# A change to a kernel

A Trainium2 kernel in raw Bass. Each change is traced through the code before it is run; then its result is given, and at the end why.

## The inputs

From the reference program:

~~~python
D_MODEL = 1024
BATCH = 1
SEQ = 1024
DEPTH = 1
HEAD_DIM = 64
GDN_HEADS = 6
GDN_DIM = GDN_HEADS * HEAD_DIM
GDN_CONV = 4
GDN_CHUNK = 64
NSA_HEADS = 6
NSA_KV_HEADS = 2
NSA_GROUP = NSA_HEADS // NSA_KV_HEADS
NSA_DIM = NSA_HEADS * HEAD_DIM
NSA_KV_DIM = NSA_KV_HEADS * HEAD_DIM
CMP_STRIDE = 16
CMP_LEN = 2 * CMP_STRIDE
SEL_BLOCK = 64
SEL_TOPK = 8
WINDOW = 512
Q_BLOCK = 128
CONV_CH = 256
CONV_WIDTH = 31
MIX_DIM = GDN_DIM + NSA_DIM + CONV_CH
D_FF = 2816
FFN_CONV = 3
ROPE_THETA = 10000.0
EPS = 1e-6
NEG = -1e30
FORCE = 1e4
SPLIT_SIZES = (GDN_DIM, GDN_DIM, GDN_DIM, GDN_DIM, GDN_HEADS, GDN_HEADS,
               NSA_DIM, NSA_KV_DIM, NSA_KV_DIM, NSA_KV_DIM, NSA_KV_DIM, NSA_KV_DIM, NSA_KV_DIM,
               3 * NSA_HEADS, 2 * CONV_CH)
IN_DIM = sum(SPLIT_SIZES)
kernel_name = "hybrid_gdn_nsa_conformer_block"
_drawn_inputs = setup_inputs
def setup_inputs(seed: int = 0) -> dict:
    key = jax.random.key(seed)
    ks = jax.random.split(key, 26)
    f32 = jnp.float32
    nrm = lambda k, shape, sc: jax.random.normal(k, shape, f32) * sc
    gain = lambda k, n: 1.0 + 0.05 * jax.random.normal(k, (DEPTH, n), f32)
    dt = jnp.exp(jax.random.uniform(ks[10], (DEPTH, GDN_HEADS), f32, math.log(1e-3), math.log(1e-1)))
    return {
        "x": jax.random.normal(ks[0], (BATCH, SEQ, D_MODEL), f32),
        "positions": (jnp.arange(SEQ, dtype=jnp.int32)[None, :]
                      + jax.random.randint(ks[1], (BATCH, 1), 0, SEQ, dtype=jnp.int32)),
        "norm_mix_pre": gain(ks[2], D_MODEL),
        "norm_mix_post": gain(ks[3], D_MODEL),
        "norm_ffn_pre": gain(ks[4], D_MODEL),
        "norm_ffn_post": gain(ks[5], D_MODEL),
        "w_in": nrm(ks[6], (DEPTH, D_MODEL, IN_DIM), D_MODEL ** -0.5),
        "w_out": nrm(ks[7], (DEPTH, MIX_DIM, D_MODEL), MIX_DIM ** -0.5),
        "gdn_conv_w": nrm(ks[8], (DEPTH, GDN_CONV, 3 * GDN_DIM), GDN_CONV ** -0.5),
        "gdn_a_log": jnp.log(jax.random.uniform(ks[9], (DEPTH, GDN_HEADS), f32, 1.0, 16.0)),
        "gdn_dt_bias": dt + jnp.log(-jnp.expm1(-dt)),
        "gdn_norm_g": gain(ks[11], HEAD_DIM),
        "nsa_cmp_wk": nrm(ks[12], (DEPTH, CMP_LEN, HEAD_DIM, HEAD_DIM), (CMP_LEN * HEAD_DIM) ** -0.5),
        "nsa_cmp_wv": nrm(ks[13], (DEPTH, CMP_LEN, HEAD_DIM, HEAD_DIM), (CMP_LEN * HEAD_DIM) ** -0.5),
        "nsa_cmp_pe_k": nrm(ks[14], (DEPTH, CMP_LEN, HEAD_DIM), 0.02),
        "nsa_cmp_pe_v": nrm(ks[15], (DEPTH, CMP_LEN, HEAD_DIM), 0.02),
        "cc_dw_w": nrm(ks[16], (DEPTH, CONV_WIDTH, CONV_CH), CONV_WIDTH ** -0.5),
        "cc_dw_b": nrm(ks[17], (DEPTH, CONV_CH), 0.02),
        "cc_ln_g": gain(ks[18], CONV_CH),
        "cc_ln_b": nrm(ks[19], (DEPTH, CONV_CH), 0.02),
        "ffn_w_up": nrm(ks[20], (DEPTH, D_MODEL, 2 * D_FF), D_MODEL ** -0.5),
        "ffn_conv_w": nrm(ks[21], (DEPTH, FFN_CONV, 2 * D_FF), FFN_CONV ** -0.5),
        "ffn_w_down": nrm(ks[22], (DEPTH, D_FF, D_MODEL), D_FF ** -0.5),
    }
def setup_inputs(seed=0):
    import zlib
    import numpy as np
    out = dict(_drawn_inputs(seed))
    spreads = {}
    factors = {'nsa_cmp_pe_k': 22.322, 'nsa_cmp_pe_v': 4.584, 'cc_dw_b': 3.027, 'cc_ln_b': 5.28}
    for name, (base, spread) in spreads.items():
        noise = np.random.default_rng([zlib.crc32(name.encode()), seed]).standard_normal(out[name].shape)
        drawn = base * np.exp(spread * noise) if base else spread * noise
        out[name] = __import__('jax').numpy.asarray(drawn.astype(out[name].dtype))
    for name, factor in factors.items():
        out[name] = (out[name] * factor).astype(out[name].dtype)
    return out
~~~

## The kernel

This version passes the check below. Parts that the changes do not touch are left out, as marked.

~~~python
import math
from contextlib import ExitStack
import numpy as np
import concourse.bass as bass
from concourse import mybir
F32 = mybir.dt.float32
BF16 = mybir.dt.bfloat16
I32 = mybir.dt.int32
F32R = mybir.dt.float32r
ACT = mybir.ActivationFunctionType
ALU = mybir.AluOpType
AX = mybir.AxisListType
P = 128
S = 1024
D = 1024
NT = S // P
KD = D // P
HD = 64
# ... lines 19 to 22 left out
KV = 2
# ... lines 24 to 51 left out
PIECE_USE = [1 + PIECE_SEM[:n].count(c) for n, c in enumerate(PIECE_SEM)]
# ... lines 53 to 59 left out
class Regions:
    def __init__(self, arena):
        self.arena = arena
    def view(self, at, shape, dtype=F32):
        words = int(np.prod(shape)) // (2 if dtype == BF16 else 1)
        v = self.arena[:, at:at + words]
        if dtype != F32:
            v = v.bitcast(dtype)
        if len(shape) > 1:
            names = " ".join(f"d{i}" for i in range(len(shape)))
            v = v.rearrange(f"p ({names}) -> p {names}", **{f"d{i}": n for i, n in enumerate(shape)})
        return v
def bc(ap, dim, n):
    v = ap.unsqueeze(dim)
    shape = list(v.shape)
# ... lines 75 to 78 left out
        self.sem, self.n = sem, 0
# ... lines 80 to 124 left out
def ring(sizes, ends):
    at, places, after = 0, [], []
    for i, (n, r) in enumerate(sizes):
# ... lines 128 to 132 left out
        old = [k for k, p in enumerate(places) if p < at + n and at < p + sizes[k][0]]
# ... lines 134 to 137 left out
THREADS = {
# ... lines 139 to 146 left out
    "w": [("WO", c) for c in range(KD)],
# ... lines 148 to 162 left out
assert not any(list(left) for left in _next.values())
HT = NT // 2
LATE = {
    "n_ph": ("pcol_tp", 3),
    "n_cv": ("prow_zeroed", 1),
    "n_ou": ("pos_zeroed", 1),
    "qkv_st": ("prow_in", 224),
    "qk_in0": ("pos_in", 64),
    "kc_hi": ("rope_arg", 2),
    "kc_lo": ("pool_own", 4),
    "qk_in1": ("w_gate", 128),
    "wo_mm": ("cm_done", 18),
    "v_tp": ("h_tp", 8),
    "up_mm": ("tm_done", 16),
    "dn_mm": ("kT_done", 8),
    "dn_t": ("cc_tp", 8),
    "wo_hi": ("w_hi", 28),
    "w_sq": ("ssq", 16),
    "w_ln": ("rms", 8),
    "w_rs": ("tap0", 9),
    "v_sq": ("qkv_ready", 9),
    "v_ln": ("z_out", 3),
    "v_rs": ("kT_out", 8),
    "v_hi": ("h_hi", 8),
    "up_hi": ("w_hi", 36),
    "up_tap": ("tm_act", 16),
    "up_silu": ("cu_out", 4),
    "f_sq": ("ssq", 24),
    "f_ln": ("rms", 16),
    "f_rs": ("tap0", 17),
    "dn_hi": ("w_hi", 80),
    "ap_hi": ("rope_tab", 2),
    "ap_lo": ("rot", 40),
# ... lines 196 to 201 stand in the diff
    "wo_lo": ("w_lo", 28),
    "x1": ("h_lo", 8),
    "v_lo": ("rot", 32),
    "up_lo": ("w_lo", 33),
    "up_prod": ("ident_ready", 2),
    "dn_lo": ("w_lo", 77),
    "fin": ("h_lo", 16),
    "wo_st0": ("w_st0", 160),
# ... lines 210 to 215 stand in the diff
    "dn_st0": ("w_st0", 224),
# ... lines 217 to 224 stand in the diff
def build(nc, a, out, scratch, qkv_mid):
    ctx = ExitStack()
    with ctx:
        sem_names = {}
        def sem(name):
            if name not in sem_names:
                sem_names[name] = ctx.enter_context(nc.semaphore(name))
            return sem_names[name]
        def late(name, value=0):
            early, base = LATE[name]
            return sem(early), base + value
        arena_at = -(-nc.sbuf_base // 32) * 32
        arena = ctx.enter_context(nc.sbuf_tensor("arena", [P, 53200], F32))
        R = Regions(arena)
        def shaped(t, shape):
            names = " ".join(f"d{i}" for i in range(len(shape)))
            return t[:, :].rearrange(f"p ({names}) -> p {names}", **{f"d{i}": n for i, n in enumerate(shape)})
        def rounded(name, at, shape):
            return shaped(nc.alloc_sbuf_tensor_at(name, [P, math.prod(shape)], F32R, offset=arena_at + 4 * at), shape)
        def plain(name, at, shape):
            return shaped(nc.alloc_sbuf_tensor_at(name, [P, math.prod(shape)], F32, offset=arena_at + 4 * at), shape)
        psum = ctx.enter_context(nc.psum_tensor("psum", [P, 8, 512], F32))
        h_p = rounded("h_p", 0, [KD, S])
        h_q = rounded("h_q", 8192, [KD, S])
        x_in = [R.view(16384 + 1024 * s, [S]) for s in range(4)]
        x_hn = [plain(f"x_hn{s}", 40032 + 1024 * s, [S]) for s in range(2)]
        gmix = R.view(42080, [S])
        xsq = R.view(46176, [S])
        st_at = [20480 + 1024 * (n % 3) for n in range(22)] + [27648, 27648, 28160, 49760, 26624, 28160]
# ... lines 254 to 256 left out
        cm_w = [[rounded(f"cm_{x}{c}", w, [KD, P]) for x, w in zip("pq", cm_at[c])] for c in range(3)]
        kv_w = [[rounded(f"kv_{x}{c}", w, [2, 4 * P]) for x, w in zip("pq", kv_at[c])] for c in range(4)]
        q_w = [[rounded(f"qw_{x}{c}", w, [2, QCOLS]) for x, w in zip("pq", q_at[c])] for c in range(4)]
        kc_w = [rounded("kc_p", 27136, [KD, P]), rounded("kc_q", 43104, [KD, P])]
        vc_w = [rounded("vc_p", 24576, [KD, P]), rounded("vc_q", 25600, [KD, P])]
        y_qkv = [R.view(23552 + 1024 * c, [S]) for c in range(3)]
        def piece(n):
            kind, c = PIECES[n]
            if kind == "cm":
                return R.view(st_at[n], [KD, P]), cm_w[c % 3]
# ... lines 267 to 270 left out
            return R.view(st_at[n], [KD // 2, P]), [w[:, 4 * c:4 * c + 4] for w in (kc_w if kind == "kc" else vc_w)]
# ... lines 272 to 278 left out
        ks = [rounded(f"ks{s}", ks_at[s], [2 * KV, 2, HD]) for s in range(2)]
# ... lines 280 to 282 left out
        v_q = [rounded(f"v_q{kind}", w, [NT, KV * HD]) for kind, w in enumerate((39008, 28672))]
# ... lines 284 to 310 left out
        ident = small([P])
# ... lines 312 to 318 left out
        assert at[0] <= 53200 - 2 * HT * P
# ... lines 320 to 351 left out
        selb = small([KV, NSLC])
        selT = small([KV, P], BF16)
        wck = R.view(48224, [CLEN, HD])
        wcv = R.view(0, [CLEN, HD])
        m1 = [44128]
        def mix1(shape, dtype=F32):
            w = int(np.prod(shape)) // (2 if dtype == BF16 else 1)
            v_ = R.view(m1[0], shape, dtype)
            m1[0] += w
            return v_
        m2 = [42336]
        def mix2(shape, dtype=F32):
            w = int(np.prod(shape)) // (2 if dtype == BF16 else 1)
            v_ = R.view(m2[0], shape, dtype)
            m2[0] += w
            return v_
        Umask = mix1([CH])
        SL = mix1([P])
        strict = mix1([CH])
        Ucum = mix1([P])
        half_ones = [mix1([P]) for _ in range(2)]
        blk_of = mix1([S], BF16)
        cmask = mix1([NT, CH], BF16)
        nm = mix1([LEVELS, CH])
        up1 = mix1([CH])
        assert m1[0] <= 46176
        m1[0] = 8192
        ctok = R.view(46176, [NT, CCH])
# ... lines 380 to 386 stand in the diff
        kTn = mix1([3, P])
        kbT = mix1([3, P])
        qT = mix1([3, P])
        Drhs = mix1([GH, CH])
        DTc = mix1([GH, CH])
        DTs = mix1([GH, CH])
        LTc = mix1([GH, CH])
        sq = R.view(m1[0] - 2 * GDIM, [2 * GH, HD])
        Xc, Tc, MIc = Drhs, qg, kb
        Sbd = mix1([3, P])
        p_area = m1[0]
        p_size = 16384 - m1[0]
        p_at, p_after = ring([((key_blocks(t, kind)[1] - key_blocks(t, kind)[0]) * P, t >= 4) for t, kind, _ in GROUPS
                              for _ in range(GRP)], (p_size, p_size + 5 * 768))
        m1[0] = 24576
        vn = mix1([GH, HD])
        on = mix1([GH, HD])
        sq2 = mix1([GH, HD])
        vcbd = mix1([3, P])
        ptc = mix1([3, P])
        assert m1[0] <= 26624
        ck_cos, ck_sin, ck = [vn.rearrange("p h d -> p (h d)")[:, P * c:P * c + HD] for c in range(3)]
        cv = on.rearrange("p h d -> p (h d)")[:, 0:HD]
        ck_rows = [slice(CH * kv, CH * kv + NCMP) for kv in range(KV)]
        kct = rounded("kct", 24576 + 2 * GDIM, [2, HD])
        kctf = plain("kctf", 24576 + 2 * GDIM, [2 * HD])
        kdec = [mix2([GH, HD]) for _ in range(2)]
        qgT = [mix2([3, P]) for _ in range(2)]
        assert m2[0] <= 44128
        def mix2r(name, shape):
            mix2(shape)
            return rounded(name, m2[0] - math.prod(shape), shape)
        m2[0] = 27776
        qstk = [mix2r(f"qstk{kv}", [GRP, P]) for kv in range(KV)]
        assert m2[0] <= 28672
        m2[0] = 20480
        pt_p = [mix2r(f"pt_p{c}", [GDIM]) for c in range(2)]
        pt_q = [mix2r(f"pt_q{c}", [GDIM]) for c in range(2)]
        ot = mix2([GRP, P])
        assert m2[0] <= 22528
        m2[0] = 22528
        uu = [mix2([GH, HD]) for _ in range(2)]
        nwT = [mix2([3, P]) for _ in range(2)]
        QTc = [mix2([GH, CH])]
        assert m2[0] <= 24576
        m2[0] = 46176
        QTc.append(mix2([GH, CH]))
        csc = mix2([NH, CH])
        oacc = mix2([NH, HD])
        otmp = mix2([NH, HD])
# ... lines 437 to 448 stand in the diff
        h2_p = rounded("h2_p", 34816, [KD, S])
# ... lines 450 to 458 stand in the diff
        y_up = [R.view(18432 + 1024 * c, [S]) for c in range(2)]
        dn_slot = (2, 0, 1, 3)
        dn_st = [R.view(slot_at[c], [D]) for c in dn_slot]
        dn_p = [rounded(f"dn_p{c}", slot_at[c] + 1024, [D]) for c in dn_slot]
        dn_q = [rounded(f"dn_q{c}", slot_at[c] + 2048, [D]) for c in dn_slot]
        ap_at = (52176, 27648, 37888, 38912)
        ap_p = [rounded(f"ap_p{c}", w, [HT * P]) for c, w in enumerate(ap_at)]
        ap_q = [rounded(f"ap_q{c}", w + HT * P, [HT * P]) for c, w in enumerate(ap_at)]
        gpost_ffn = R.view(40960, [D])
        y_dn = R.view(43008, [NT, D])
        x1r = lambda t: y_dn[:, (t + HT) % NT]
        junk2 = R.view(39936, [D])
        dn_ps = [psum[:, 2 * c:2 * c + 2, :].rearrange("p a b -> p (a b)") for c in range(HT)]
        tq_ps = psum[:, 6:8, :].rearrange("p a b -> p (a b)")
        wm_ps = [psum[:, 2 * c:2 * c + 2, :].rearrange("p a b -> p (a b)") for c in range(3)]
        up_ps = [psum[:, 4 * c:4 * c + 4, :].rearrange("p (g a) b -> p g (a b)", g=2) for c in range(2)]
        cm_ps = [psum[:, 2 * s:2 * s + 2, :].rearrange("p a b -> p (a b)") for s in range(2)]
        x_ps = [psum[:, 4 + 2 * s:6 + 2 * s, :].rearrange("p a b -> p (a b)") for s in range(2)]
        glu = x_ps
        conf_ps = psum[:, 4:8, :].rearrange("p a b -> p (a b)")
        block = ctx.enter_context(nc.Block())
        x_d, w_in = a["x"], a["w_in"]
        def conf_transposes(pe):
            pe.wait_ge(sem("cc_conv"), 1)
            for t in range(NT):
                for c in range(2):
                    ins = pe.transpose(conf_ps[:, t * CCH + c * P:t * CCH + (c + 1) * P], cacc[:, c, t * P:(t + 1) * P], ident)
                ins.then_inc(sem("cc_tp"), 1)
# ... lines 487 to 499 left out
        def conf_back(pe):
            pe.wait_ge(sem("cc_nrm"), NT)
            for t in range(NT):
                for c in range(2):
                    ins = pe.transpose(x_ps[c][:, t * P:(t + 1) * P], ctok[:, t, c * P:(c + 1) * P], ident)
# ... lines 505 to 561 left out
        def mixer_constants(pool, own, part):
# ... lines 563 to 585 left out
            elif part == CONST_PARTS - 1:
# ... lines 587 to 591 left out
                for i in range(4):
                    for half, rows in enumerate((LO, HI)):
# ... lines 594 to 626 left out
        def mixer_pool(pool):
# ... lines 628 to 637 left out
            def A1b(t):
# ... lines 639 to 645 left out
                if t >= 2:
                    pool.wait_ge(sem("b_dm"), 2 * t - 2)
# ... lines 648 to 692 left out
        def mixer_act(act):
            flat = lambda x: x.rearrange("p h d -> p (h d)")
            def I0():
# ... lines 696 to 698 left out
                for c in range(2):
                    for par, rows in enumerate((LO, HI)):
# ... lines 701 to 709 left out
            def I4():
                act.wait_ge(sem("vc_mm"), 1)
                act.wait_ge(sem("kc_zero"), 2)
                for kv, rows in enumerate(ck_rows):
# ... lines 714 to 717 left out
            def A1a(t):
                act.wait_ge(sem("g_qk"), t + 1)
                for i in range(2):
                    act.activation(flat(sq)[:, GDIM * i:GDIM * i + GDIM], psum[:, i, 0:GDIM], ACT.Square).then_inc(sem("g_sq"), 1)
# ... lines 722 to 740 left out
            def C1(t):
# ... lines 742 to 744 left out
                act.activation(flat(sq2), psum[:, 3, 0:GDIM], ACT.Square).then_inc(sem("c_sq"), 1)
# ... lines 746 to 759 left out
                act.activation(ptc.rearrange("p h c -> p (h c)"), psum[:, 6, 0:GDIM], ACT.Copy).then_inc(sem("n_pt"), 1)
            def Nidx(t):
                act.wait_ge(sem("n_ptm"), pt_use(("Nidx", t)) + 1)
                act.activation(selT[0:NSLC], psum[0:NSLC, 6, 0:2 * P].rearrange("p (k c) -> p k c", k=KV), ACT.Copy).then_inc(sem("n_pt"), 1)
            def Nx(t, kind, h):
                k0, k1 = key_blocks(t, kind)
                u = s_use(t, kind, h)
                n = (k1 - k0) * P
                act.wait_ge(sem("n_mx"), u + 1)
                if p_after[u] is not None:
                    t_, kind_, kv_ = GROUPS[p_after[u] // GRP]
                    act.wait_ge(sem("n_ptm"), pt_use(("NT", t_, kind_, kv_, key_blocks(t_, kind_)[1] - 1)) + 1)
                act.activation(probs(u), s_psum(u, n), ACT.Exp,
                               bias=nmx[:, u % 2:u % 2 + 1], accum_out=psums[:, NH * kind + h:NH * kind + h + 1]).then_inc(sem("n_exp"), 1)
            def NT_(*of):
                x = nsa_nt.index(("NT",) + of)
                act.wait_ge(sem("n_ptm"), pt_use(("NT",) + of) + 1)
                act.activation(pt_p[x % 2], psum[:, 6, 0:GDIM], ACT.Copy, scale=SPLIT_W).then_inc(late("n_ph")[0], 1)
            def Nu(t, kind, kv):
                rows = (LO, HI)[kv]
                act.wait_ge(sem("n_om"), GROUPS.index((t, kind, kv)) + 1)
                act.activation(flat(ot)[rows], psum[rows, 7, 0:GDIM], ACT.Copy).then_inc(late("n_ou")[0], 1)
            def No(t):
                act.wait_ge(sem("n_ptm"), pt_use(("No", t)) + 1)
                tok = slice(t * P, (t + 1) * P)
                act.activation(mix[:, 3:6, tok], psum[:, 6, 0:GDIM].rearrange("p (h c) -> p h c", h=3), ACT.Copy).then_inc(sem("n_pt"), 1)
            def WO(c):
                act.wait_ge(*late(f"wo_st{c % 2}", 16 * (c // 2 + 1)))
                if c == 2:
# ... lines 789 to 794 stand in the diff
                act.activation(wo_p[c], wo_st[c % 2], ACT.Copy, scale=1.0 - SPLIT_W).then_inc(late("wo_hi")[0], 1)
            def WM(t):
                act.wait_ge(sem("c_m"), NT)
                mix_split_hi(act, t)
            run(dict(I0=I0, I2=I2, I3=I3, I4=I4, WO=WO, WM=WM, A1a=A1a, A1s=A1s, A2a=A2a, A2b=A2b, A3a=A3a, A4=A4, C1=C1, C1s=C1s, Nq=Nq, Nc1=Nc1, Nc2=Nc2,
                     Nidx=Nidx, Nx=Nx, NT=NT_, Nu=Nu, No=No))
        def mixer_dve(v):
            flat = lambda x: x.rearrange("p h d -> p (h d)")
            own = Count(sem("dve_own2"))
            def then(ins):
                own.up(ins)
                own.settle(v)
            v.wait_ge(sem("cm_done"), NU_CM)
            then(v.memset(Sbd, 0.0))
            def I1():
                v.wait_ge(sem("kc_mm"), 1)
                v.wait_ge(sem("kc_zero"), 2)
                for tab, dst in ((cos_t, ck_cos), (sin_t, ck_sin)):
                    for rows in ck_rows:
                        v.tensor_tensor(dst[rows].rearrange("p (c d) -> p c d", d=32), psum[rows, 3, 0:HD].rearrange("p (c d) -> p c d", d=32),
                                        bc(tab[rows, NT], 1, 2), ALU.mult).then_inc(sem("kc_mul"), 1)
            def I2():
                v.wait_ge(*late("kc_hi", 1))
                v.scalar_tensor_tensor(out=kct[:, 1], in0=kct[:, 0], scalar=1.0 - 1.0 / SPLIT_W, in1=ck, op0=ALU.mult, op1=ALU.add)\
                    .then_inc(late("kc_lo")[0], 1)
            def A1r(t):
                v.wait_ge(sem("g_sq"), 2 * t + 2)
                v.tensor_reduce(ss, sq, AX.X, ALU.add).then_inc(sem("g_ss"), 1)
            def A1n(t):
# ... lines 824 to 874 left out
            def B2(t, c):
                n = 2 * t + c
                v.wait_ge(sem("b_dm"), n + 1)
                ps = psum[:, 2, 0:GDIM].rearrange("p (h c) -> p h c", h=3)
                for rows in (LO, HI):
                    v.tensor_tensor(Sbd[rows, :, rows], Sbd[rows, :, rows], ps[rows, :, rows], ALU.add).then_inc(sem("b_S"), 1)
# ... lines 881 to 970 left out
        def mixer_pe(pe):
            def I0():
# ... lines 973 to 975 left out
                for i, m in enumerate((Ucum, SL, half_ones[0], half_ones[1])):
# ... lines 977 to 989 left out
            def I2():
                pe.wait_ge(*late("kc_lo", 1))
                pe.wait_ge(sem("gp_exp"), 6)
                pe.transpose(psum[:, 2, 256:256 + KV * CH], kctf, ident).then_inc(sem("kcT_mm"), 1)
# ... lines 994 to 996 left out
            def blocks(bank, src, s):
                for p in range(3):
                    ins = pe.transpose(psum[:, bank, p * P:(p + 1) * P], src[:, p * P:(p + 1) * P], ident)
                return ins.then_inc(sem(s), 1)
            flat = lambda x: x.rearrange("p h d -> p (h d)")
            def A1a(t):
# ... lines 1003 to 1007 left out
                for i in range(2):
                    for p in range(3):
                        ins = pe.transpose(psum[:, i, p * P:(p + 1) * P], qkt[t % 2][:, 3 * i + p], ident)
                ins.then_inc(sem("g_qk"), 1)
            def A1b(t):
                pe.wait_ge(sem("g_n"), 2 * t + 2)
                for p in range(3):
                    ins = pe.transpose(psum[:, 0, p * P:(p + 1) * P], qkt[t % 2][:, 6 + p], ident)
# ... lines 1016 to 1027 left out
            def quarters(product, s):
                for swap in range(2):
                    for h in range(GH):
                        par = (LO, HI)[h % 2]
                        ins = product(h, par, (LO, HI)[h % 2 ^ swap])
# ... lines 1033 to 1081 left out
            def B1(t, c):
# ... lines 1083 to 1085 left out
                if n:
                    pe.wait_ge(sem("b_S"), 2 * n)
# ... lines 1088 to 1103 left out
            def B2(t, c):
# ... lines 1105 to 1109 left out
                ins.then_inc(sem("b_dm"), 1)
# ... lines 1111 to 1113 left out
            def C2(t):
                pe.wait_ge(sem("c_on"), t + 1)
                pe.wait_ge(sem("b_S"), 4 * t + 4)
# ... lines 1117 to 1121 left out
            def Nq(t, kv):
# ... lines 1123 to 1126 left out
                for g in range(GRP):
                    ins = pe.transpose(psum[:, 6, g * P:(g + 1) * P], qsf[t][:, GRP * kv + g], ident)
# ... lines 1129 to 1140 left out
            def Nc2(t):
                pt_free(("Nc2", t))
                pe.wait_ge(sem("n_pc0"), 1) if t == 0 else pe.wait_ge(sem("n_pcn"), t + 1)
                for p in range(3):
                    ins = pe.transpose(psum[:, 6, p * P:(p + 1) * P], csc.rearrange("p h c -> p (h c)")[:, p * P:(p + 1) * P], ident)
# ... lines 1146 to 1155 left out
            def Nidx(t):
                pt_free(("Nidx", t))
                pe.wait_ge(sem("n_sel"), 2 * (t - 3))
                for kv in range(KV):
                    ins = pe.transpose(psum[0:NSLC, 6, kv * P:(kv + 1) * P], selb[:, kv], ident)
# ... lines 1161 to 1187 left out
            def NT_(t, kind, kv, b):
# ... lines 1189 to 1192 left out
                for g in range(GRP):
                    ins = pe.transpose(psum[:, 6, g * P:(g + 1) * P], probs(u + g)[:, (b - k0) * P:(b - k0 + 1) * P], ident)
# ... lines 1195 to 1203 left out
                    elif n:
                        pe.wait_ge(*late("n_ou", n))
                for w, p in ((v_p[:, b, kind], pt_p[x % 2]), (v_q[kind][:, b], pt_q[x % 2])):
                    ins = pe.matmul(psum[:, 7, 0:GDIM], w, p, start=b == k0 and p is pt_p[x % 2], stop=True, skip_group_check=True)
                if b == k1 - 1:
                    ins.then_inc(sem("n_om"), 1)
            def Nb(t, kind):
                pt_free(("Nb", t, kind))
                pe.wait_ge(*late("n_ou", GROUPS.index((t, kind, 1)) + 1))
                for g in range(GRP):
                    ins = pe.transpose(psum[:, 6, g * P:(g + 1) * P], ot[:, g], ident)
                ins.then_inc(sem("n_ptm"), 1)
            def No(t):
                pt_free(("No", t))
                pe.wait_ge(sem("n_acc"), 2 * t + 2)
                for p in range(3):
                    ins = pe.transpose(psum[:, 6, p * P:(p + 1) * P], flat(oacc)[:, p * P:(p + 1) * P], ident)
                ins.then_inc(sem("n_ptm"), 1)
            run(dict(I0=I0, I1=I1, I2=I2, I3=I3, A1a=A1a, A1b=A1b, A2a=A2a, A2b=A2b, A3a=A3a, A3b=A3b, M=M, X=X, XT=XT, A4=A4, B1=B1, B2=B2, B3=B3,
                     C2=C2, Nq=Nq, Nc1=Nc1, Nc2=Nc2, Nc3=Nc3, Nidx=Nidx, Ns=Ns, NT=NT_, NV=NV, Nb=Nb, No=No))
        def mix_split_hi(act, t):
            act.wait_ge(sem("c_m"), t + 1)
            act.wait_ge(sem("n_pt"), pt_use(("No", t)) + 1)
            act.wait_ge(sem("cc_act"), 2)
            if t >= 3:
                act.wait_ge(*late("wo_mm", max(x for x in range(t) if mixp_of(x) == mixp_of(t)) + 1))
            act.activation(mix_p[mixp_of(t)], mix[:, :, t * P:(t + 1) * P], ACT.Copy, scale=SPLIT_W).then_inc(sem("mx_hi"), 1)
        def mix_split_lo(v, t):
            v.wait_ge(sem("mx_hi"), t + 1)
# ... lines 1233 to 1243 stand in the diff
            for c in range(KD):
                if c >= 2:
                    wo_ready(sp, c - 2)
                sp.dma_start(wo_st[c % 2], a["w_out"][0, c * P:(c + 1) * P, :]).then_inc(late(f"wo_st{c % 2}")[0], 16)
            sp.wait_ge(sem("n_sm"), 2 * NH * NT)
# ... lines 1249 to 1276 stand in the diff
                act.wait_ge(*late("w_ln", t + 1))
# ... lines 1278 to 1284 stand in the diff
                act.activation(wrs[:, NT + t:NT + t + 1], wrs[:, NT + t:NT + t + 1], ACT.Exp, scale=-0.5).then_inc(late("v_rs")[0], 1)
            def H(t):
                act.wait_ge(*late("v_tp", t + 1))
                act.activation(h2_p[:, :, t * P:(t + 1) * P], tq_ps.rearrange("p (k c) -> p k c", k=KD), ACT.Copy, scale=SPLIT_W)\
                    .then_inc(late("v_hi")[0], 1)
# ... lines 1290 to 1298 stand in the diff
                v.wait_ge(*late("w_rs", t + 1))
                if t == 0:
                    v.wait_ge(sem("gpost_in"), 32)
# ... lines 1302 to 1312 stand in the diff
                tok = slice(t * P, (t + 1) * P)
                v.scalar_tensor_tensor(out=h2_q[:, :, tok], in0=h2_p[:, :, tok], scalar=1.0 - 1.0 / SPLIT_W,
                                       in1=tq_ps.rearrange("p (k c) -> p k c", k=KD), op0=ALU.mult, op1=ALU.add).then_inc(late("v_lo")[0], 1)
            wrun(dict(P=W1, N=WN, H=H, S=lambda t: mix_split_lo(v, t)))
        def up_products(pe, u, halves):
            j, g = divmod(u, 2)
            for k in range(KD):
                for w, x in ((up_p[up_slot(u)], h2_p), (up_q[up_slot(u)], h2_q)):
                    for h in halves:
                        ins = pe.matmul(up_ps[j % 2][:, g, h * 512:(h + 1) * 512], w[:, k], x[:, k, h * 512:(h + 1) * 512],
                                        start=k == 0 and x is h2_p, stop=True, skip_group_check=True)
            return ins
        def wout_pe(pe):
            def product(t, ks, first, last):
                pe.wait_ge(sem("mx_lo"), t + 1)
                if t >= 3 and first:
                    pe.wait_ge(*late("w_y", t - 2))
                for k in ks:
                    if t < 2:
# ... lines 1332 to 1371 stand in the diff
            sp.dma_start(up_st[up_slot(u)], a["ffn_w_up"][0].rearrange("(k p) n -> p k n", p=P)[:, :, j * P + g * DFF:(j + 1) * P + g * DFF])\
                .then_inc(late(f"up_st{u % 3}")[0], 16)
        def up_loads(sp):
            for u in range(3, NU):
                sp.wait_ge(*late("up_lo", u - 2))
                up_load(sp, u)
        def up_split_hi(act, u):
            act.wait_ge(*late(f"up_st{u % 3}", 16 * (u // 3 + 1)))
            if u >= 3:
                act.wait_ge(*late("up_mm", u - 2))
            act.activation(up_p[up_slot(u)], up_st[up_slot(u)], ACT.Copy, scale=1.0 - SPLIT_W).then_inc(late("up_hi")[0], 1)
        def up_split_lo(pool, u):
            pool.wait_ge(*late("up_hi", u + 1))
            pool.tensor_tensor(up_q[up_slot(u)], up_st[up_slot(u)], up_p[up_slot(u)], ALU.subtract).then_inc(late("up_lo")[0], 1)
        def tap(n, u):
            j, g = divmod(u, 2)
            col = PC_FCONV + (2 * n + g) * NF + j
            return pcol[:, col:col + 1]
        def up_y(u):
            j, g = divmod(u, 2)
            return act_f[j] if g else y_up[j % 2]
        def up_act(act):
            for s in range(2):
                act.wait_ge(sem(f"x1_st{s}"), 16 * NT // 2)
            for u in range(NU):
                j, g = divmod(u, 2)
                act.wait_ge(*late("up_mm", u + 1))
                if g == 0 and j >= 2:
# ... lines 1400 to 1445 left out
        def dn_used(act, kk):
            m, k = divmod(kk, NF)
            if k == NF - 1:
                act.wait_ge(*late("dn_t", HT * m + HT))
# ... lines 1450 to 1461 left out
        def act_rows(kk):
            m, k = divmod(kk, NF)
            return act_f[k][:, HT * P * m:HT * P * (m + 1)]
# ... lines 1465 to 1478 left out
        def down_loads(sp):
# ... lines 1480 to 1485 left out
            def x1_loads(m):
                for t in range(HT):
                    sp.dma_start(x1r(HT * m + t), scratch[(HT * m + t) * P:(HT * m + t + 1) * P, :]).then_inc(late(f"x1r{t}")[0], 16)
            def stores(m):
                for t in range(HT * m, HT * m + HT):
# ... lines 1491 to 1495 left out
            for kk in range(3, DN):
# ... lines 1497 to 1504 left out
                if kk == NF + 12:
                    sp.wait_ge(sem("stored"), 16 * HT)
# ... lines 1507 to 1509 left out
        def down_act(act):
            act.preload_act_table_set("natural_log_exp_and_others")
            def norm(t):
                act.wait_ge(*late("dn_t", t + 1))
                act.activation(junk2, dn_ps[t % HT], ACT.Square, accum_out=wss[:, t:t + 1]).then_inc(late("f_sq")[0], 1)
                act.wait_ge(*late("f_sq", t + 1))
                act.activation(wrs[:, t:t + 1], wss[:, t:t + 1], ACT.Ln, bias=eps_w, scale=1.0 / D).then_inc(late("f_ln")[0], 1)
                act.wait_ge(*late("f_ln", t + 1))
                act.activation(wrs[:, t:t + 1], wrs[:, t:t + 1], ACT.Exp, scale=-0.5).then_inc(late("f_rs")[0], 1)
            for kk in range(3, DN):
                if kk == NF + 2:
                    for t in range(HT):
# ... lines 1522 to 1524 left out
            for t in range(HT, NT):
                norm(t)
        def down_pool(pool):
            def add(t):
                pool.wait_ge(*late("f_y", t + 1))
                pool.wait_ge(*late(f"x1r{t % HT}", 16 * (t // HT + 1)))
# ... lines 1531 to 1535 left out
            for t in range(HT, NT, 2):
                add(t)
        def down_dve(v):
            def finish(t):
# ... lines 1540 to 1542 left out
                if t >= HT and t % 2:
                    v.wait_ge(sem("fin_v"), (t - HT) // 2 + 1)
                elif t >= HT:
                    v.wait_ge(*late("fin", (t - HT) // 2 + 1))
                v.scalar_tensor_tensor(out=y_dn[:, t], in0=dn_ps[t % HT], scalar=wrs[:, t:t + 1], in1=gpost_ffn,
                                       op0=ALU.mult, op1=ALU.mult).then_inc(late("f_y")[0], 1)
                if t % 2:
                    v.wait_ge(*late("f_y", t + 1))
                    v.wait_ge(*late(f"x1r{t % HT}", 16 * (t // HT + 1)))
                    v.tensor_tensor(y_dn[:, t], y_dn[:, t], x1r(t), ALU.add).then_inc(sem("fin_v"), 1)
            for kk in range(2, DN):
                if kk == NF + 2:
                    for t in range(HT):
                        finish(t)
                act_split_lo(v, kk)
            for t in range(HT, NT):
                finish(t)
        def down_pe(pe):
            def pair(kk, t, first, last):
                s = kk % 4
                tok = slice((t % HT) * P, (t % HT + 1) * P)
                for x, w in ((ap_p[s], dn_p[s]), (ap_q[s], dn_q[s])):
                    for n in range(2):
                        ins = pe.matmul(dn_ps[t % HT][:, n * 512:(n + 1) * 512], x[:, tok], w[:, n * 512:(n + 1) * 512],
# ... lines 1567 to 1573 left out
            for m in range(2):
                k0 = NF * m
                tiles = range(HT * m, HT * m + HT)
                for part in (tiles[:HT - 1], tiles[HT - 1:]):
                    for k in range(2):
                        ready(k0 + k)
                        for t in part:
                            if k == 0 and m:
                                pe.wait_ge(*late("f_y", t - HT + 1))
                            elif k == 0:
                                pe.wait_ge(*late("up_conv", NU - HT + 1 + t))
# ... lines 1585 to 1654 left out
        def h_hi(act, t):
            act.wait_ge(sem("h_tp"), t + 1)
            act.activation(h_p[:, :, t * P:(t + 1) * P], x_ps[t % 2].rearrange("p (k c) -> p k c", k=KD), ACT.Copy, scale=SPLIT_W)\
                .then_inc(sem("h_hi"), 1)
        def h_lo(v, t):
            v.wait_ge(sem("h_hi"), t + 1)
            tok = slice(t * P, (t + 1) * P)
            v.scalar_tensor_tensor(out=h_q[:, :, tok], in0=h_p[:, :, tok], scalar=1.0 - 1.0 / SPLIT_W,
                                   in1=x_ps[t % 2].rearrange("p (k c) -> p k c", k=KD), op0=ALU.mult, op1=ALU.add).then_inc(sem("h_lo"), 1)
# ... lines 1664 to 1671 left out
        def k_hi(act, t):
# ... lines 1673 to 1675 left out
            act.activation(ks[t % 2][:, :, 0], kr[t % 2].rearrange("p w (k d) -> p (w k) d", k=KV), ACT.Copy, scale=SPLIT_W)\
                .then_inc(sem("k_hi"), 1)
        def k_lo(v, t):
            v.wait_ge(sem("k_hi"), t + 1)
            v.scalar_tensor_tensor(out=ks[t % 2][:, :, 1], in0=ks[t % 2][:, :, 0], scalar=1.0 - 1.0 / SPLIT_W,
# ... lines 1681 to 1703 left out
        def kt_transpose(pe, t):
            pe.wait_ge(sem("k_lo"), t + 1)
            for w in range(2 * KV):
                ins = pe.transpose(tm_bank("T", t)[:, w * P:(w + 1) * P], ksf[t % 2][:, w], ident)
            ins.then_inc(sem("kT_done"), 1)
        @block.sync
        def _(sp):
            for t in range(2):
                sp.dma_start(x_in[t], x_d[0, t * P:(t + 1) * P, :]).then_inc(sem(f"x_in{t}"), 16)
            piece_load(sp, 0)
            for t in range(2, 4):
                sp.dma_start(x_in[t], x_d[0, t * P:(t + 1) * P, :]).then_inc(sem(f"x_in{t}"), 16)
# ... lines 1716 to 1741 left out
            for t in range(4, NT):
                sp.wait_ge(sem("h_scaled"), t - 3)
                sp.dma_start(x_in[t % 4], x_d[0, t * P:(t + 1) * P, :]).then_inc(sem(f"x_in{t % 4}"), 16)
# ... lines 1745 to 1753 left out
        def _(pool):
# ... lines 1755 to 1760 left out
            own.up(pool.memset(ident, 0.0))
            own.up(pool.memset(identb, 0.0))
            own.settle(pool)
            for m in (ident, identb):
# ... lines 1765 to 1809 left out
        def _(act):
            act.dma_start(gmix, a["norm_mix_pre"][0].partition_broadcast(P)).then_inc(sem("gmix_in"), 16)
            act.preload_act_table_set("natural_log_exp_and_others")
            act.wait_ge(sem("pool_own"), 4)
            for t in range(NT):
                act.wait_ge(sem(f"x_in{t % 4}"), 16 * (t // 4 + 1))
                act.activation(xsq, x_in[t % 4], ACT.Square, accum_out=ssq[:, t:t + 1]).then_inc(sem("ssq"), 1)
                act.wait_ge(sem("ssq"), 2 * t + 1)
                act.activation(rms[:, t:t + 1], ssq[:, t:t + 1], ACT.Ln, bias=eps_c, scale=1.0 / D).then_inc(sem("ssq"), 1)
# ... lines 1819 to 1896 left out
        def _(v):
# ... lines 1898 to 1921 left out
            for t in range(NT):
# ... lines 1923 to 1925 left out
                if t == 0:
                    v.wait_ge(sem("gmix_in"), 16)
# ... lines 1928 to 2033 left out
            for j, (dst, pe0) in enumerate(((kcat, PC_PEK), (vcat, PC_PEV))):
# ... lines 2035 to 2045 left out
        def _(pe):
            def unit(i, halves=(0, 1), ks=range(KD)):
# ... lines 2048 to 2057 left out
                for k in ks:
# ... lines 2059 to 2065 left out
            for t in range(NT):
                if t == 1:
                    pe.wait_ge(sem("prow_in"), 16 * 14)
                    for j in range(3):
                        pe.transpose(psum[:, 2, j * P:(j + 1) * P], prow[:, j, :], ident).then_inc(sem("pcol_tp"), 1)
# ... lines 2071 to 2073 left out
                for k in range(KD):
                    ins = pe.transpose(x_ps[t % 2][:, k * P:(k + 1) * P], x_hn[t % 2][:, k * P:(k + 1) * P], ident)
                ins.then_inc(sem("h_tp"), 1)
                if t >= NT // 2:
# ... lines 2078 to 2080 left out
                    unit(t // 2 - 2, (0,), range(t % 2 * KD // 2, (t % 2 + 1) * KD // 2))
# ... lines 2082 to 2086 left out
            for n, (name, t) in enumerate(TM_STEPS):
# ... lines 2088 to 2094 left out
                for k in range(KD):
                    if t == 0 and k % 2 == 0:
                        pe.wait_ge(sem("w_lo"), 1 + max(PIECES.index((name.lower(), c)) for c in range(k // 2 + 1)))
                    for side, x in enumerate((h_p, h_q)):
# ... lines 2099 to 2112 left out
def kernel(**inputs):
# ... lines 2114 to 2124 left out
    out = nc.dram_tensor("out_0", (1, S, D), F32, kind="ExternalOutput").ap()
    scratch = nc.dram_tensor("x_mid", (S, D), F32, kind="Internal").ap()
# ... lines 2127 to 2130 left out
~~~

## The check

Each version is built for the chip and then run in the instruction-level simulator with its race detector on. The run must end, and the outputs must be finite and agree with the reference within bounds. A version can fail by a data race, a semaphore race, a deadlock, NaN or inf, wrong values, a read of memory that it has not written, or a refusal by the build. The simulator fills memory that was never written with NaN and refuses most reads of bytes that still belong to an earlier tile.

## Change 1, to the kernel above

~~~diff
--- before.py
+++ after.py
@@ -196,6 +196,7 @@
     "w_y": ("h_scaled", 8),
     "v_hn": ("v_hn", 0),
     "wo_lv": ("conv_done", 9),
+    "wo_used": ("b_dm", 16),
     "up_c1": ("rot_mul", 16),
     "up_conv": ("up_conv", 0),
     "f_y": ("cc_ag", 8),
@@ -210,6 +211,7 @@
     "wo_st1": ("w_st1", 112),
     "xr_in0": ("x_in0", 32),
     "xr_in1": ("x_in1", 32),
+    "xr_in2": ("gmix_in", 16),
     "up_st0": ("x_in2", 32),
     "up_st1": ("x_in3", 32),
     "up_st2": ("w_gate", 192),
@@ -217,8 +219,8 @@
     "dn_st1": ("w_st1", 176),
     "dn_st2": ("w_st2", 112),
     "dn_st3": ("w_st3", 64),
-    "x1r0": ("x_in0", 96),
-    "x1r1": ("x_in1", 96),
+    "x1r0": ("x_in0", 80),
+    "x1r1": ("x_in1", 80),
     "x1r2": ("gpost_in", 32),
     "x1r3": ("gp_in", 32),
 }
@@ -380,7 +382,7 @@
         mix = plain("mix", 0, [KD, S])
         cact = mix[:, 6:8]
         mix_q = rounded("mix_q", 0, [KD, S])
-        mixp_at = [29696 + 1024 * c for c in (0, 1, 2, 0, 1, 2, 0, 2)]
+        mixp_at = [29696 + 1024 * c for c in (0, 1, 2, 0, 1, 2, 0, 1)]
         mix_p = [rounded(f"mix_p{c}", 29696 + 1024 * c, [KD, P]) for c in range(3)]
         mixp_of = lambda t: (mixp_at[t] - 29696) // 1024
         qn, kn, kb, kbg, qg, vb = [mix1([GH, HD]) for _ in range(6)]
@@ -437,12 +439,12 @@
         cmpg = mix2([NSLC, NSLC])
         cmpe = mix2([NSLC, NSLC])
         assert m2[0] <= 48224
-        wo_at = [8192, 10240, 26624, 12288, 14336, 16384, 18432, 24576]
+        wo_at = [8192, 10240, 26624, 14336, 16384, 18432, 12288, 24576]
         wo_p = [rounded(f"wo_p{c}", w, [D]) for c, w in enumerate(wo_at)]
         wo_q = [rounded(f"wo_q{c}", w + 1024, [D]) for c, w in enumerate(wo_at)]
         wo_st = [R.view(w, [D]) for w in (48224, 49248)]
         x1 = [R.view(20480 + 1024 * c, [D]) for c in range(2)]
-        xr = [R.view(22528 + 1024 * c, [D]) for c in range(2)]
+        xr = [R.view(w, [D]) for w in (22528, 23552, 28672)]
         hn2 = xr
         gpost_mix = R.view(32768, [D])
         gffn = R.view(33792, [D])
@@ -450,9 +452,9 @@
         h2_q = rounded("h2_q", 43008, [KD, S])
         wss, wrs = stat_a[:, 0:2 * NT], stat_b[:, 0:2 * NT]
         act_f = [R.view(w, [S]) for w in [*range(0, 15360, S), *range(20480, 28672, S)]][:NF]
-        slot_at = (28672, 15360, 31744, 34816)
-        up_at = (*slot_at[:3], 12288)
-        up_slot = lambda u: 3 if u == 2 else u % 3
+        slot_at = (28672, 31744, 15360, 34816)
+        up_at = (*slot_at[:3], 8192, 12288)
+        up_slot = lambda u: 3 + u if u < 2 else u % 3
         up_st = [R.view(w, [KD, P]) for w in up_at]
         up_p = [rounded(f"up_p{c}", w + 1024, [KD, P]) for c, w in enumerate(up_at)]
         up_q = [rounded(f"up_q{c}", w + 2048, [KD, P]) for c, w in enumerate(up_at)]
@@ -789,6 +791,8 @@
                     act.wait_ge(sem("n_sm"), 2 * NH * NT)
                 if c == 3:
                     act.wait_ge(sem("n_ptm"), pt_use(nsa_nt[-1]) + 1)
+                if c == 6:
+                    act.wait_ge(sem("b_S"), 4 * NT)
                 if c == 7:
                     act.wait_ge(sem("c_m"), NT)
                     act.wait_ge(*late("n_cv", NT))
@@ -1233,11 +1237,13 @@
             tok = slice(t * P, (t + 1) * P)
             v.scalar_tensor_tensor(out=mix_q[:, :, tok], in0=mix_p[mixp_of(t)], scalar=1.0 - 1.0 / SPLIT_W, in1=mix[:, :, tok],
                                    op0=ALU.mult, op1=ALU.add).then_inc(sem("mx_lo"), 1)
-        W_STEPS = ("P0 P1 S3 N0 P2 N1 S4 H0 N2 P3 H1 S5 N3 P4 S6 H2 N4 P5 S7 H3 N5 P6 H4 X0 X1 N6 P7 X2 H5 N7 H6 H7").split()
+        W_STEPS = ("P0 P1 S3 N0 P2 S5 N1 S4 H0 N2 P3 S6 H1 N3 P4 S7 H2 N4 P5 H3 N5 H4 X0 X1 H5 P6 P7 X2 N6 N7 H6 H7").split()
+        W_LAST = (0, 1, 6, 3, 4, 5, 2, 7)
         def wrun(steps):
             for x in W_STEPS:
                 if x[0] in steps:
                     steps[x[0]](int(x[1:]))
+        W_DVE = 6
         def wout_loads(sp):
             sp.wait_ge(sem("g_v"), NT)
             sp.wait_ge(sem("n_ptm"), pt_use(("Nq", NT - 1, 1)) + 1)
@@ -1249,28 +1255,25 @@
             sp.wait_ge(sem("n_ptm"), pt_use(("No", NT - 1)) + 1)
             sp.wait_ge(sem("b_S"), 4 * NT)
             sp.wait_ge(sem("c_m"), NT)
-            for t in range(2):
+            for t in range(3):
                 sp.dma_start(xr[t], x_d[0, t * P:(t + 1) * P, :]).then_inc(late(f"xr_in{t}")[0], 16)
             sp.dma_start(gpost_mix, a["norm_mix_post"][0].partition_broadcast(P)).then_inc(sem("gpost_in"), 16)
             sp.wait_ge(sem("gpost_in"), 16)
             sp.dma_start(gffn, a["norm_ffn_pre"][0].partition_broadcast(P)).then_inc(sem("gpost_in"), 16)
             for t in range(NT):
                 if t == 6:
-                    sp.wait_ge(*late("w_sq", 7))
-                    up_load(sp, 0)
-                    sp.wait_ge(*late("v_tp", 6))
-                    up_load(sp, 1)
-                    up_load(sp, 2)
-                    sp.dma_start(xr[1], x_d[0, 7 * P:8 * P, :]).then_inc(late("xr_in1")[0], 16)
+                    for u in range(3):
+                        sp.wait_ge(*late("wo_used", u + 1))
+                        up_load(sp, u)
                 sp.wait_ge(*late("x1", t + 1))
                 sp.dma_start(scratch[t * P:(t + 1) * P, :], x1[t % 2]).then_inc(sem(f"x1_st{t % 2}"), 16)
                 if t < 5:
                     sp.wait_ge(*late("v_tp", t + 1))
-                    sp.dma_start(xr[t % 2], x_d[0, (t + 2) * P:(t + 3) * P, :]).then_inc(late(f"xr_in{t % 2}")[0], 16)
+                    sp.dma_start(xr[t % 3], x_d[0, (t + 3) * P:(t + 4) * P, :]).then_inc(late(f"xr_in{t % 3}")[0], 16)
         def wout_act(act):
             def W1(t):
                 act.wait_ge(*late("wo_mm", t + 1))
-                act.activation(mix_p[mixp_of(t)].rearrange("p k c -> p (k c)"), wm_ps[t % 3], ACT.Square,
+                act.activation(mix_p[mixp_of(t)].rearrange("p k c -> p (k c)"), wm_ps[(t + 1) % 3], ACT.Square,
                                accum_out=wss[:, t:t + 1]).then_inc(late("w_sq")[0], 1)
                 act.wait_ge(*late("w_sq", t + 1))
                 act.activation(wrs[:, t:t + 1], wss[:, t:t + 1], ACT.Ln, bias=eps_w, scale=1.0 / D).then_inc(late("w_ln")[0], 1)
@@ -1278,7 +1281,7 @@
                 act.activation(wrs[:, t:t + 1], wrs[:, t:t + 1], ACT.Exp, scale=-0.5).then_inc(late("w_rs")[0], 1)
             def WN(t):
                 act.wait_ge(*late("x1", t + 1))
-                act.activation(hn2[t % 2], x1[t % 2], ACT.Square, accum_out=wss[:, NT + t:NT + t + 1]).then_inc(late("v_sq")[0], 1)
+                act.activation(hn2[t % 3], x1[t % 2], ACT.Square, accum_out=wss[:, NT + t:NT + t + 1]).then_inc(late("v_sq")[0], 1)
                 act.wait_ge(*late("v_sq", t + 1))
                 act.activation(wrs[:, NT + t:NT + t + 1], wss[:, NT + t:NT + t + 1], ACT.Ln, bias=eps_c, scale=1.0 / D).then_inc(late("v_ln")[0], 1)
                 act.wait_ge(*late("v_ln", t + 1))
@@ -1290,9 +1293,11 @@
             wrun(dict(P=W1, N=WN, H=H, S=lambda t: mix_split_hi(act, t), X=lambda u: up_split_hi(act, u)))
         def wout_pool(pool):
             def W1(t):
+                if t >= W_DVE:
+                    return
                 pool.wait_ge(*late("w_y", t + 1))
-                pool.wait_ge(*late(f"xr_in{t % 2}", 16 * (t // 2 + 1)))
-                pool.tensor_tensor(x1[t % 2], x1[t % 2], xr[t % 2], ALU.add).then_inc(late("x1")[0], 1)
+                pool.wait_ge(*late(f"xr_in{t % 3}", 16 * (t // 3 + 1)))
+                pool.tensor_tensor(x1[t % 2], x1[t % 2], xr[t % 3], ALU.add).then_inc(late("x1")[0], 1)
             wrun(dict(P=W1, X=lambda u: up_split_lo(pool, u)))
         def wout_dve(v):
             def W1(t):
@@ -1302,11 +1307,16 @@
                 if t >= 2:
                     v.wait_ge(sem(f"x1_st{t % 2}"), 16 * (t // 2))
                     v.wait_ge(*late("v_hn", t - 1))
-                v.scalar_tensor_tensor(out=x1[t % 2], in0=wm_ps[t % 3], scalar=wrs[:, t:t + 1], in1=gpost_mix,
+                v.scalar_tensor_tensor(out=x1[t % 2], in0=wm_ps[(t + 1) % 3], scalar=wrs[:, t:t + 1], in1=gpost_mix,
                                        op0=ALU.mult, op1=ALU.mult).then_inc(late("w_y")[0], 1)
+                if t >= W_DVE:
+                    v.wait_ge(*late("w_y", t + 1))
+                    v.wait_ge(*late(f"xr_in{t % 3}", 16 * (t // 3 + 1)))
+                    v.wait_ge(*late("x1", t))
+                    v.tensor_tensor(x1[t % 2], x1[t % 2], xr[t % 3], ALU.add).then_inc(late("x1")[0], 1)
             def WN(t):
                 v.wait_ge(*late("v_rs", t + 1))
-                v.scalar_tensor_tensor(out=hn2[t % 2], in0=x1[t % 2], scalar=wrs[:, NT + t:NT + t + 1], in1=gffn,
+                v.scalar_tensor_tensor(out=hn2[t % 3], in0=x1[t % 2], scalar=wrs[:, NT + t:NT + t + 1], in1=gffn,
                                        op0=ALU.mult, op1=ALU.mult).then_inc(late("v_hn")[0], 1)
             def H(t):
                 v.wait_ge(*late("v_hi", t + 1))
@@ -1332,40 +1342,47 @@
                         wo_ready(pe, k)
                     for x, w in ((mix_p[mixp_of(t)], wo_p[k]), (mix_q[:, :, t * P:(t + 1) * P], wo_q[k])):
                         for n in range(2):
-                            ins = pe.matmul(wm_ps[t % 3][:, n * 512:(n + 1) * 512], x[:, k], w[:, n * 512:(n + 1) * 512],
+                            ins = pe.matmul(wm_ps[(t + 1) % 3][:, n * 512:(n + 1) * 512], x[:, k], w[:, n * 512:(n + 1) * 512],
                                             start=first and k == ks[0] and w is wo_p[k], stop=True, skip_group_check=True)
                 if last:
                     ins.then_inc(late("wo_mm")[0], 1)
+                return ins
             def turn(t):
                 pe.wait_ge(*late("v_hn", t + 1))
                 if t:
                     pe.wait_ge(*late("v_lo", t))
                 for k in range(KD):
-                    ins = pe.transpose(tq_ps[:, k * P:(k + 1) * P], hn2[t % 2][:, k * P:(k + 1) * P], ident)
+                    ins = pe.transpose(tq_ps[:, k * P:(k + 1) * P], hn2[t % 3][:, k * P:(k + 1) * P], ident)
                 ins.then_inc(late("v_tp")[0], 1)
             def up_begin(u):
                 if u == 0:
                     pe.wait_ge(*late("v_lo", HT))
                 pe.wait_ge(*late("up_lo", u + 1))
-                if u < 2:
-                    pe.wait_ge(*late("w_y", NT - 1 + u))
+                pe.wait_ge(*late("w_y", NT - 2 + u))
                 up_products(pe, u, (0,))
             for k in range(KD):
                 for t in range(2):
                     product(t, [k], k == 0, k == KD - 1)
             product(2, range(KD), True, True)
-            for t in range(3, NT):
-                ks = [4, 5, 3, 6, 0, 1, 2, 7] if t == NT - 1 else list(range(KD))
-                product(t, ks[:HT], True, False)
+            for t in range(3, NT - 2):
+                product(t, range(HT), True, False)
                 turn(t - 3 if t == 3 else t - 2)
-                product(t, ks[HT:], False, True)
+                product(t, range(HT, KD), False, True)
                 if t == 3:
                     turn(1)
-            up_begin(0)
+            for n, k in enumerate(W_LAST):
+                product(NT - 2, [k], n == 0, n == KD - 1)
+                ins = product(NT - 1, [k], n == 0, n == KD - 1)
+                if n in (1, 3, 4):
+                    ins.then_inc(late("wo_used")[0], 1)
+                if n == 1:
+                    turn(NT - 4)
+                if n == 5:
+                    turn(NT - 3)
+            for u in range(3):
+                up_begin(u)
             turn(NT - 2)
-            up_begin(1)
             turn(NT - 1)
-            up_begin(2)
         NU = 2 * NF
         def up_load(sp, u):
             j, g = divmod(u, 2)
~~~

### Trace

1. The hunks, in order.
 - `LATE`: `wo_used` on `b_dm` from 16, `xr_in2` on `gmix_in` from 16, `x1r0`/`x1r1` bases 96 to 80.
 - `mixp_at[7]` goes from slot 2 to slot 1.
 - `wo_at` is permuted, and `xr` gains a third buffer at 28672.
 - `slot_at`, `up_at` and `up_slot` change: u=0 at 8192, u=1 at 12288, u=2 at 15360.
 - `WO(6)` waits for `b_S` 32.
 - `W_STEPS` is reordered, with S5 before S4; `W_LAST` and `W_DVE` are new.
 - `wout_loads` loads three x tiles ahead and gates the up loads on `wo_used`.
 - `wm_ps` index becomes `(t + 1) % 3`, and `hn2` goes by `t % 3`.
 - The adds of tiles 6 and 7 move to Vector.
 - PE interleaves tiles 6 and 7 by k, and turns and `up_begin` move.

2. Semaphore bases. x_in0 stands at 32. Tiles 0, 3, 6 add 48, giving 80, the new base of `x1r0`. Tiles 1, 4, 7 do the same for x_in1. `gmix_in` has one visible load (16); tiles 2 and 5 are awaited at 32 and 48, matching `16 * (t // 3 + 1)` plus 16. `b_dm` gets 16 increments from B2, all by PE, and PE also makes the three `wo_used` ones. Vector's last B2 wait (16) precedes the `mx_lo` that PE needs first. Counts agree.

3. Does an early up load overwrite w_out data still in use? u=0 covers 8192–11264: wo0 and `wo_p[1]`. u=1 covers 12288–15360: wo6 and `wo_p[3]`. u=2 covers 15360–18432: `wo_q[3]` and wo4. `W_LAST` is 0,1,6,3,4,5,2,7, with increments after n=1 (k 0,1), n=3 (k 6,3) and n=4 (k 4). Each is on the matmul of tile 7, after tile 6's. The Trainium skill's TensorE page states that matmuls complete in program order, so each load follows its last reader. `ins` never also carries `wo_mm`, since that is n=7.

4. Placement of wo3 to wo6 in the mixer. The six views from 8192 reach 10496, three more 11648, four more 13184, Sbd 13568, then the probability ring. wo3, wo4 and wo5 (14336–20480) lie in or past the ring, behind the c==3 wait for the last NT transpose. wo6 (12288–14336) touches DTs, LTc and Sbd. `b_S` has two increments for each of 16 chunks, 32, so Sbd's last writer is past, and B1's reads precede it. Could that wait block ACT against a later ACT step? The thread table is left out; c==7 already waits for `c_m` NT right after, and c==3 waits for the end of attention. No printed line makes a cycle.

5. S5 before S4 looks wrong, because the waits are counts. ACT: S5 makes `mx_hi` 5, S4 makes it 6. Vector's S5 waits for 6, so it stalls until ACT has run N1 and S4. ACT's N1 needs `x1` 2, from Vector P1 and Pool P1, both earlier; S4 needs `wo_mm` 2. No cycle. Vector S5 then makes `mx_lo` 5, and `product(4)` waits for 5. Does PE read `mix_q` tile 4 before S4 has written it?

6. PE order is product 3a, turn(0), 3b, turn(1), product 4a. turn(1) waits for `v_lo` 1, incremented by Vector's H0. Vector's list is S5, N1, S4, H0, and the PSUM page of the Trainium skill calls that queue strict FIFO. So S4 has finished before turn(1) passes, and product(4) follows it. `product(5)` waits for 6, which is both. The suspicion of step 5 ends there.

7. Slots of `mix_p`. S3 follows P0 (`wo_mm` 1), S5 follows P2 (3), S4 follows P1 (2), S6 follows P3 (`wo_mm` 4), S7 follows P4 (5, last user of slot 1 is tile 4). The squares' junk writes come earlier on ACT.

8. PSUM. Tiles 0, 1, 2 use banks 2–3, 4–5, 0–1. Tile 0's product waits for `mx_lo` 1, behind `c_m` 8, and PE has already passed its last attention transposes, whose waits cover the exps. Tile 6 (banks 2–3) waits for `w_y` 4, tile 3's; tile 7 (4–5) waits for `w_y` 5, tile 4's. `up_begin(0)` writes bank 0 after `w_y` 6 (tile 5), u=1 bank 2 after 7 (tile 6), u=2 bank 4 after 8 (tile 7). ACT's squares precede `w_rs`, hence `w_y`. The turns use banks 6–7 only.

9. xr and x1. The load of tile t+3 waits for `v_tp` t+1, the transposes of `hn2[t % 3]`. xr[2], 28672–29696, was `v_q[1]`; SP waits for No(7) first, after all NV products. ACT's junk write to `hn2` waits for `x1` t+1, after the add. For tile 6, Vector waits for `w_y` 7, `xr_in0` 48 and `x1` 6 before its increment; tile 7 waits for `x1` 7. Pool's six increments thus precede Vector's two. x1[0] for tile 6 waits for the store of tile 4 (`x1_st0` 48) and `v_hn` 5.

10. Deadlock over the tail. H4 needs turn(4), after n=1: `v_hn` 5 and `v_lo` 4 are before H4 in Vector's list. PE runs to n=4 with no other wait, so `wo_used` reaches 3. SP reaches t=6 after `v_tp` 5 and `x1` 6, loads the three, and X0, X1 proceed. turn(5) needs `v_hn` 6 and `v_lo` 5, from N5 and H4. Then `wo_mm` 8, P6, P7, X2; `up_begin(2)` needs `up_lo` 3 and `w_y` 8, neither depending on turn(6). N6, N7 come before H6, and turn(7) needs `v_lo` 7 from H6. The chain ends.

11. Later up slots. u=3 loads 28672 after `x1` 8, hence after `wo_mm` 8 and turn(5), the last reader of xr[2]. Its splits write 29696 and 30720 after `up_mm` 1. u=4 stages at 31744, the dead `mix_p[2]`. Its halves write 32768 and 33792, gpost and gffn; ACT waits for `up_mm` 2, and up_begin gives no increment, so the second halves follow turn(7) and `v_hn` 8. `act_f[8..14]` are written from j=8 on, long after u=0 and 1. The down slots keep their indices: 2, 0, 1 are freed by u=41, 42, 43.

12. Weighing: nothing traced fails. The riskiest new access is PE's read of `mix_q` tile 4 under a count met by S5; turn(1)'s `pe.wait_ge(*late("v_lo", t))` closes it. What remains is the unprinted thread order around `WO(6)`. The forecast is a pass.

Verdict before the run: it passes the check (chance of passing: 80 in 100).

### Result

The version passed the check.

## Why change 1 passed

A near version deadlocked:

~~~text
DeadlockException: Deadlock detected!
simulate(): machine quiescent with 20 timeline(s) still parked — deadlock:
  core 0 I-1307: parked on SemWait { wait: SyncWait { sync_type: semaphore, id: 100, ant_name: Some("x_in0"), wait_mode: sem_ge_imm, wait_value: Some(112), wait_reg: None }, receive_overhead_ns: 35 }
  core 0 I-13802: parked on SemWait { wait: SyncWait { sync_type: semaphore, id: 171, ant_name: Some("cc_ag"), wait_mode: sem_ge_imm, wait_value: Some(11), wait_reg: None }, receive_overhead_ns: 29 }
[cut]
~~~

From that version to this one:

~~~diff
--- before.py
+++ after.py
@@ -220,6 +220,6 @@
     "dn_st2": ("w_st2", 112),
     "dn_st3": ("w_st3", 64),
-    "x1r0": ("x_in0", 96),
-    "x1r1": ("x_in1", 96),
+    "x1r0": ("x_in0", 80),
+    "x1r1": ("x_in1", 80),
     "x1r2": ("gpost_in", 32),
     "x1r3": ("gp_in", 32),
~~~

`x_in0` is reused by name, so each base in `LATE` must equal the increments made before that use. The x loads of tiles 0 and 4 bring it to 32. With `xr[t % 3]`, tiles 0, 3 and 6 add 48, giving 80; `x_in1` goes the same way with tiles 1, 4 and 7. `"x1r0": ("x_in0", 80)` and `"x1r1": ("x_in1", 80)` match that.

The near version kept 96, right for four reloads per buffer. Its first wait, `late(f"x1r{t % HT}", 16 * (t // HT + 1))`, asked for 112. The first `x1_loads` only reaches 96, and the next load on that semaphore comes after `sp.wait_ge(sem("stored"), 16 * HT)`, which needs the sums being waited for.

The message shows I-1307 parked on `x_in0` at 112. The park on `cc_ag` at 11 is `f_y` 3. It follows likely because Vector's `finish(1)` stops on `x1r1`, so the `f_y` of tile 2 is never made. That the semaphore never exceeds 96 before the stores comes from the code; the unmet wait comes from the message.

Elsewhere, the early up loads over w_out data are held by `wo_used`, incremented on tile 7's matmuls. The skill's TensorE page says matmuls complete in program order.

On a chip. No chip run of this version is shown, and a pass in the simulator leaves that open.

The trace in hindsight. Step 2 decided it: it recounted 32 plus 48 and got 80 for both semaphores, the lines the near version has wrong. It did not follow the down-phase waits.

Step 4 is short in one place: "wo6 (12288–14336) touches DTs, LTc and Sbd". DTc covers 12032–12416 and the probability ring starts at 13568, so wo6 also touches both. The ring part falls behind the `c == 3` wait, which precedes c 6 on ACT if the chunks run in order; DTc is not argued.

Step 4 also rested on the unprinted thread table for the place of `WO(6)`. The pass settles that no deadlock or race follows there in the simulator.

To carry over. When a buffer rotation changes from two to three, recount how many loads each reused semaphore receives and correct every later base that starts from that count, including those of a later phase.
